# A change to a kernel

A Trainium2 kernel in Tile. Each change is traced through the code before it is run; then its result is given, and at the end why.

## The inputs

From the reference program:

~~~python
D_MODEL = 2048
BATCH = 1
SEQ = 512
DEPTH = 1
CTX_LEN = 256
GRID_W = 64
D_MIX = D_MODEL
D_SSD = D_MIX // 2
D_HYENA = D_MIX - D_SSD
SSD_HEAD_DIM = 64
SSD_HEADS = D_SSD // SSD_HEAD_DIM
SSD_GROUPS = 2
SSD_HPG = SSD_HEADS // SSD_GROUPS
SSD_STATE = 128
SSD_CONV = 3
SSD_CHUNK = 128
D_XBC = D_SSD + 2 * SSD_GROUPS * SSD_STATE
HY_SHORT = 3
HY_EMB = 33
HY_BANDS = (HY_EMB - 1) // 2
HY_ORDER = 64
HY_TARGET = 1e-2
HY_FAST_PCT = 0.3
HY_SLOW_PCT = 1.5
D_FF = -(-8 * D_MODEL // (3 * 256)) * 256
N_IN = D_SSD + D_XBC + 2 * SSD_HEADS + 3 * D_HYENA
RMS_EPS = 1e-6
POS_THETA = 10000.0
kernel_name = 'hymba_ssd_hyena_diffusion_block'
~~~

The reference program's inputs, by name, type and shape:

~~~text
x: float32 [1, 512, 2048]
c: float32 [1, 2048]
ctx: float32 [1, 256, 2048]
c_ctx: float32 [2048]
w_ada: float32 [1, 2048, 12288]
b_ada: float32 [1, 12288]
norm_mix_pre: float32 [1, 2048]
norm_mix_post: float32 [1, 2048]
norm_ffn_pre: float32 [1, 2048]
norm_ffn_post: float32 [1, 2048]
w_in: float32 [1, 2048, 5664]
ssd_conv_w: float32 [1, 3, 1536]
ssd_conv_b: float32 [1, 1536]
ssd_a_log: float32 [1, 2, 16]
ssd_dt_bias: float32 [1, 2, 16]
ssd_d: float32 [1, 16]
ssd_norm: float32 [1, 1024]
hy_conv_w: float32 [1, 3, 3072]
hy_conv_b: float32 [1, 3072]
hy_w1: float32 [1, 33, 64]
hy_b1: float32 [1, 64]
hy_w2: float32 [1, 64, 64]
hy_b2: float32 [1, 64]
hy_w3: float32 [1, 64, 64]
hy_b3: float32 [1, 64]
hy_w4: float32 [1, 64, 2048]
hy_freq: float32 [1, 64]
hy_bias: float32 [1, 1024]
w_out: float32 [1, 2048, 2048]
w_gate: float32 [1, 2048, 5632]
w_up: float32 [1, 2048, 5632]
w_down: float32 [1, 5632, 2048]
~~~

## The kernel

This version passes the check below. Parts that the changes do not touch are left out, as marked.

~~~python
from contextlib import ExitStack
import numpy as np
import concourse.bass as bass
import concourse.tile as tile
from concourse import mybir
from concourse._compat import with_exitstack
F32 = mybir.dt.float32
F32R = mybir.dt.float32r
BF16 = mybir.dt.bfloat16
AF = mybir.ActivationFunctionType
ALU = mybir.AluOpType
PSUM = bass.MemoryType.PSUM
DRAM = bass.MemoryType.DRAM
D = 2048
L = 512
LC = 256
KT = D // 128
NFF = 5632
# ... lines 19 to 24 stand in the diff
AX = 3
AH = 2
A0 = 2
AZ = 3
AW = 1
PC = 1.3
PX = 0.65
YC = 1
FG = 2
FP = 2
FQ = (1,)
YF = 5
YT = 2
PS = 1.6
# ... lines 39 to 41 left out
V_ADA = 0
# ... lines 43 to 45 left out
V_FPOST = 144
# ... lines 47 to 52 left out
V_N = 320
LE, GE, GT, LT = 0, 1, 2, 3
@with_exitstack
def block_kernel(ctx: ExitStack, tc: tile.TileContext, I: dict, out: bass.AP, dbg=None, stop=None):
    nc = tc.nc
    dbg = dbg or {}
    def pool(name, bufs=1, side="left", **kw):
        return tc.tile_pool(name=name, bufs=bufs, side=side, **kw)
    def act(o, i, f, bias=0.0, scale=1.0):
        nc.scalar.activation(out=o, in_=i, func=f, bias=bias, scale=scale)
    def stt(o, a, s, b, op0, op1):
        nc.vector.scalar_tensor_tensor(out=o, in0=a, scalar=s, in1=b, op0=op0, op1=op1)
    def tt(e, o, a, b, op):
        e.tensor_tensor(out=o, in0=a, in1=b, op=op)
    def mm(o, lhsT, rhs, start, stop):
        nc.tensor.matmul(o, lhsT, rhs, start=start, stop=stop)
    def dump(name, src):
        if name in dbg:
            nc.sync.dma_start(dbg[name], src)
    MUL, ADD, SUB, MAX, MIN = ALU.mult, ALU.add, ALU.subtract, ALU.max, ALU.min
    cst = ctx.enter_context(pool("cst"))
    big = ctx.enter_context(pool("big"))
    wp = ctx.enter_context(pool("wp"))
    acc_ps = ctx.enter_context(tc.tile_pool(name="acc_ps", bufs=4, space=PSUM))
# ... lines 77 to 83 stand in the diff
        return f"{s}_{uniq[0]}"
    def acc():
        return acc_ps.tile([128, 512], F32, tag="acc", name=nm("acc"))
    def aux():
        return aux_ps.tile([128, 512], F32, tag="aux", name=nm("aux"))
    ident = cst.tile([128, 128], F32, name="ident")
    ones = cst.tile([128, 128], F32, name="ones")
    nhalf = cst.tile([128, 4], F32, name="nhalf")
    vec = cst.tile([128, V_N], F32, name="vec")
    bc = cst.tile([128, 80], F32, name="bc")
    cc = cst.tile([128, KT, 2], F32, name="cc")
    mod = cst.tile([128, 8, 16], F32, name="mod")
    cst.tile([128, 40], F32, name="pad0")
    nc.gpsimd.memset(ones, 1.0)
# ... lines 98 to 105 stand in the diff
    credit = [0.0]
    def pump():
        credit[0] = min(credit[0] + pace[0], 4.0)
        while credit[0] >= 1 and (urgent or fillers):
            q = urgent or fillers
            try:
                next(q[0])
                credit[0] -= 1
            except StopIteration:
                q.pop(0)
    def drain(nxt=()):
        flush(nxt)
        while urgent or fillers:
            for _ in (urgent or fillers).pop(0):
                pass
    def wraw(ap):
        raw = wp.tile([128, 1024], F32, tag="raw", bufs=3, name=nm("raw"))
        n = ap.shape[-1]
        nc.sync.dma_start(raw[:, :n], ap)
        return raw
    def wload(ap, eng=nc.vector):
        raw = wraw(ap)
        n = ap.shape[-1]
        hi = wp.tile([128, 1024], F32R, tag="whi", bufs=3, name=nm("whi"))
        lo = wp.tile([128, 1024], F32R, tag="wlo", bufs=3, name=nm("wlo"))
        nc.scalar.copy(out=hi[:, :n], in_=raw[:, :n])
        tt(eng, lo[:, :n], raw[:, :n], hi[:, :n].bitcast(F32), SUB)
        return [(hi[:, o : min(o + 128, n)], lo[:, o : min(o + 128, n)]) for o in range(0, n, 128)]
    def wload_big(ap, q):
        raw = wraw(ap)
# ... lines 136 to 143 stand in the diff
    def split(hi, lo, src):
        nc.scalar.copy(out=hi, in_=src)
        tt(nc.vector, lo, src, hi.bitcast(F32), SUB)
    def mm3(o, wh, wl, xh, xl, first, last):
        mm(o, wh, xh, first, False)
        mm(o, wh, xl, False, False)
        mm(o, wl, xh, False, last)
    ahead, stash = [], []
    def push(w, body):
        if not isinstance(w, list):
            w = stash.pop(0) if stash else wload(w)
        ahead.append((w, body))
        if len(ahead) > 2:
            w, fn = ahead.pop(0)
            fn(w)
        return ahead[-1][0]
    def flush(nxt=()):
        nxt = list(nxt)
        while ahead or nxt:
            if nxt:
                stash.append(wload(nxt.pop(0)))
            if ahead:
                w, fn = ahead.pop(0)
                fn(w)
    def gemm(src, terms, c0, c1, then):
        n, job = len(terms), {}
        def body(half):
            def run(w):
                if half == 0:
                    job["p"] = acc()
                p = job["p"][:, : c1 - c0]
                for k8 in range(8):
                    k = half * 8 + k8
                    xh, xl = terms[k]
                    mm3(p, *w[k8], xh[:, c0:c1], xl[:, c0:c1], k == 0, k == n - 1)
                    if k8 % 4 == 3:
                        pump()
                if half == n // 8 - 1:
                    then(p)
            return run
        return [push(src[half], body(half)) for half in range(n // 8)]
    def ssq_add(pr, sq, nt, first, last):
        for t in range(nt):
            nc.tensor.matmul(pr[:, t : t + 1], sq[:, t * 128 : (t + 1) * 128], ones[:, 0:1],
                             start=first and t == 0, stop=last and t == nt - 1, skip_group_check=True)
    class Sumsq:
        def __init__(self, nt, acc=None, count=0):
            self.nt, self.n = nt, nt * 128
            self.acc, self.first, self.left, self.last = acc, True, count, []
        def add(self, src):
            self.left -= 1
            if self.first:
                self.first = False
                if self.acc is None:
                    self.acc = rsm.tile([128, 256], F32, tag="gs", bufs=2, name=nm("gs"))
                act(self.acc[:, : self.n], src, AF.Square)
                return
            sq = square(src, self.n)
            if self.left not in (0, 1):
                tt(nc.gpsimd, self.acc[:, : self.n], self.acc[:, : self.n], sq[:, : self.n], ADD)
            else:
                self.last.append(sq)
        def total(self):
            pr = aux()
            parts = [self.acc] + self.last
            for i, p in enumerate(parts):
                ssq_add(pr, p, self.nt, i == 0, i == len(parts) - 1)
            return pr
    def rstd_steps(sums, n, nt, dst):
        pr = sums.total()
        r4 = rsm.tile([128, 4], F32, tag="r4", name=nm("r4"))
        nc.vector.tensor_scalar(out=r4[:, :nt], in0=pr[:, :nt], scalar1=1.0 / n, scalar2=EPS, op0=MUL, op1=ADD)
        tt(nc.gpsimd, r4[:, :nt], r4[:, :nt], nhalf[:, :nt], ALU.pow)
        dg = rsm.tile([128, 4, 128], F32, tag="dg", name=nm("dg"))
        for t in range(nt):
            act(dg[:, t, :], ident, AF.Copy, scale=r4[:, t : t + 1])
# ... lines 220 to 223 left out
        nc.scalar.copy(out=dst, in_=pb[:, : nt * 128])
        yield
    def square(src, n):
        sq = rsm.tile([128, 512], F32, tag="sq", bufs=2, name=nm("sq"))
        act(sq[:, :n], src, AF.Square)
        return sq
    def pos_load(pl, pc_=None):
        pr_ = pl.tile([128, 8, 8], F32, name=nm("posr"))
        if pc_ is None:
            pc_ = pl.tile([128, 8, 64], F32, name=nm("posc"))
        nc.sync.dma_start(pr_, I["posr"])
        nc.sync.dma_start(pc_, I["posc"])
        return pr_, pc_
    def add_pos(eng, pos, o, xin, kt):
        if kt < 8:
            p = pos[0][:, kt, :].unsqueeze(2).broadcast_to([128, 8, 64])
        else:
            p = pos[1][:, kt - 8, :].unsqueeze(1).broadcast_to([128, 8, 64])
        tt(eng, o.rearrange("p (r c) -> p r c", r=8), xin.rearrange("p (r c) -> p r c", r=8), p, ADD)
    def modulated(hi, lo, xin, a, b, r, n):
        t = rsm.tile([128, 512], F32, tag="mt", bufs=2, name=nm("mt"))
        stt(t[:, :n], xin, a, r, MUL, MUL)
        act(hi, t[:, :n], AF.Identity, bias=b)
        stt(lo, t[:, :n], b, hi.bitcast(F32), ADD, SUB)
    def ada_steps(secs):
        for who, sec, slot in secs:
            for g in range(4):
                accv = wp.tile([128, 512], F32, tag="ada", name=nm("ada"))
                for pc in range(8):
                    raw = wraw(I["ada2"][sec - 1, g, pc])
                    for j in range(2):
                        kt = pc * 2 + j
                        w = raw[:, j * 512 : (j + 1) * 512]
# ... lines 257 to 259 left out
                        else:
                            stt(accv, w, cv, accv, MUL, ADD)
# ... lines 262 to 266 left out
                c0 = V_ADA + sec * 16 + g * 4
                tt(nc.vector, mod[:, slot, g * 4 : g * 4 + 4], pm[:, 0:4], vec[:, c0 : c0 + 4], ADD)
                yield
    ada_g = ada_steps([(0, 2, 4), (0, 3, 5), (0, 4, 6), (0, 5, 7)])
    def ada(n):
        for _ in range(n):
            next(ada_g, None)
    st_cm = pool("st", side="right")
    st = st_cm.__enter__()
    crow = st.tile([8, 512], F32, name="crow")
    nc.sync.dma_start(crow, I["crow"])
    nc.sync.dma_start(ident, I["ident"])
    pos = pos_load(st)
    xp = [st.tile([128, 4, 512], F32, name=f"xp{i}") for i in range(4)]
    for i in range(4):
        nc.sync.dma_start(xp[i], I["xT"][:, 4 * i : 4 * i + 4, :])
    nc.sync.dma_start(vec, I["vec"])
    rx = cst.tile([128, 512], F32, name="rx")
    cb = st.tile([128, 2, 2048], F32, name="cb")
    for w in range(2):
        for q in range(4):
            pb = aux()
            i = w * 4 + q
            mm(pb, ident[:8, i : i + 1].broadcast_to([8, 128]), crow, True, True)
            act(cb[:, w, q * 512 : (q + 1) * 512], pb, AF.Silu)
    wst = {}
    def start_gemm(k):
        for n, (wh, wl) in enumerate(wst.pop(k)):
            m = 128 if n < 5 else 32
            mm3(ps_start[n][:m], wh[:, :m], wl[:, :m], hh[k], hl[k], k == 0, k == KT - 1)
    def st_raw(ap):
        raw = st.tile([128, 1024], F32, tag="ada1", bufs=5, name=nm("ada1"))
        nc.sync.dma_start(raw, ap)
        return raw
    def st_wload(k):
        wst[k] = wload(I["w_start"][k], nc.gpsimd)
    axc = st.tile([128, 2, 16], F32, name="axc")
    psc = {}
    def scale_piece(g, pc):
        raw = st_raw(I["ada2"][0, g, pc])
        if pc == 0:
            psc[g] = aux()
        for j in range(2):
            kt = pc * 2 + j
            mm(psc[g][:2, :], cc[:, kt, :], raw[:, j * 512 : (j + 1) * 512], kt == 0, kt == KT - 1)
        if pc == 7:
            row = st.tile([2, 512], F32, tag="row", bufs=1, name=nm("row"))
            nc.scalar.copy(out=row, in_=psc[g][:2, :])
# ... lines 315 to 317 left out
            c0 = V_ADA + 16 + g * 4
            for w in range(2):
                tt(nc.vector, mod[:, 2 * w + 1, g * 4 : g * 4 + 4], pm[:, w : w + 8 : 2], vec[:, c0 : c0 + 4], ADD)
            stt(axc[:, 0, g * 4 : g * 4 + 4], mod[:, 1, g * 4 : g * 4 + 4], 1.0,
                vec[:, V_NPRE + g * 4 : V_NPRE + g * 4 + 4], ADD, MUL)
    def shift_piece(k):
        pt = st.tile([128, 2, 2], F32, tag="pt", bufs=3, name=nm("pt"))
        for half in range(2):
            raw = st_raw(I["ada1"][k, half])
            for w in range(2):
                jk = st.tile([128, 1024], BF16, tag="jk", bufs=1, name=nm("jk"))
                nc.vector.scalar_tensor_tensor(
                    out=jk, in0=raw, scalar=1.0, in1=cb[:, w, half * 1024 : (half + 1) * 1024], op0=MUL, op1=MUL,
                    accum_out=pt[:, w, half : half + 1])
        stt(mod[:, 0:4:2, k], pt[:, :, 0], vec[:, V_ADA + k : V_ADA + k + 1], pt[:, :, 1], ADD, ADD)
    class StartSum:
        def __init__(self):
            self.row, self.acc = aux(), st.tile([128, 512], F32, name="sx")
        def add(self, k, xk):
            if k == NSQ:
                act(self.acc, xk, AF.Square)
# ... lines 339 to 342 left out
            else:
                tt(nc.vector, self.acc, self.acc, sq, ADD)
        def total(self):
            mm(self.row[0:1, :], ones[:, 0:1], self.acc, NSQ == 0, True)
            row = st.tile([2, 512], F32, tag="row", bufs=1, name=nm("row"))
            nc.scalar.copy(out=row[0:1, :], in_=self.row[0:1, :])
# ... lines 349 to 362 left out
    for _ in r_steps:
# ... lines 364 to 434 left out
    def u_out(pv, px, j):
        v = hy1.tile([128, 512], F32, tag="hcv", bufs=3, name=nm("hv"))
        conv(v, pv, 512, V_HW, 24, V_HB, 16 + j)
        x1 = hy1.tile([128, 512], F32, tag="hcv", bufs=3, name=nm("hx1"))
# ... lines 439 to 481 left out
    nc.scalar.copy(out=dtT[:, 0:512], in_=ps_start[5][:32, :])
# ... lines 483 to 495 left out
    def xbc_done(j):
        def run(p):
            xbc_out(p, 512, j, BT[1] if j == 9 else None, place_x)
            ada(AX)
# ... lines 500 to 508 left out
    drain([I["w_dt"][0], I["w_dt"][1]])
# ... lines 510 to 519 left out
        nc.scalar.copy(out=dtT[:, 512:768], in_=p[:32, :])
# ... lines 521 to 537 left out
        act(e, e, AF.Exp, scale=-1.0)
# ... lines 539 to 552 left out
        for _ in range(4):
# ... lines 554 to 564 left out
    def cxbc_done(j):
        def run(p):
            xbc_out(p, 256, j, None, place_c)
# ... lines 568 to 571 left out
    drain([I["w_hy"][21, 0], I["w_hy"][21, 1]])
# ... lines 573 to 580 left out
    def states(td, B, g):
        ps = aux()
# ... lines 583 to 593 left out
    def ctx_states():
        prev = None
        for i in range(2):
            for g in range(2):
                for d in range(2):
# ... lines 599 to 603 left out
                    ps = states(t, Btc[:, c - 4, :], g)
# ... lines 605 to 611 left out
    drain([I["w_hy"][22, 0], I["w_hy"][22, 1]])
# ... lines 613 to 628 left out
    ah = sd.tile([128, 6, 32], F32R, name="ah")
    al = sd.tile([128, 6, 32], F32R, name="al")
# ... lines 631 to 639 left out
    def block_of(g, c, q4):
        ars = []
        for d in range(2):
            hi = of_heads(nc.gpsimd, f"arh{d}", 2 - d, F32R, ah.bitcast(F32), c, d, g, q4)
            lo = of_heads(nc.vector, f"arl{d}", 2 - d, F32R, al.bitcast(F32), c, d, g, q4)
# ... lines 645 to 653 left out
    def ssd():
        for g in range(2):
            seq = [3, 2, 1, 0, 1, 2, 3]
            ahead = []
# ... lines 658 to 664 left out
            for c in (3, 2, 1):
                ps = states(td, Bt[:, c, :], g)
# ... lines 667 to 672 left out
            for c in range(4):
                sl = slice(c * 128, (c + 1) * 128)
# ... lines 675 to 681 left out
                if c == 0:
                    block = block_of(g, 0, 0)
# ... lines 684 to 686 left out
                def diag(E, q4):
                    for r in range(4):
                        q = (q4 * 4 + r) * 64
                        nc.tensor.matmul(yd[:, q : q + 64], E[:, r, :], x[:, q : q + 64],
                                         start=q == 0, stop=q == 448, skip_group_check=True)
                for q4 in range(2):
                    ars, w = block
                    sg = aux()
                    for i, (d, ar) in enumerate(ars):
                        mm(sg, mr[:, d, :], ar, i == 0, i == 3)
                    if q4 == 0 or c < 3:
                        block = block_of(g, c + q4, 1 - q4)
                    E = sd.tile([128, 4, 128], F32, tag="E", bufs=2, name=nm("E"))
                    act(E.rearrange("p a b -> p (a b)"), sg, AF.Exp)
                    tt(nc.vector, E, E, sc.unsqueeze(1).broadcast_to([128, 4, 128]), MUL)
# ... lines 702 to 707 left out
                t1 = sd.tile([128, 512], F32, tag="t1", bufs=2, name=nm("t1"))
                t2 = sd.tile([128, 512], F32, tag="t2", bufs=1, name=nm("t2"))
                if c < 3:
                    td = xdd_of(x, c, 0, g)
                for d, H, t in ((0, Hf, t1), (1, Hb[c], t2)):
                    po = aux()
                    mm(po, CT[g][:, sl], H, True, True)
# ... lines 715 to 721 left out
                if c < 3:
                    ps = states(td, Bt[:, c, :], g)
                    Hn = sd.tile([128, 512], F32, tag="hf", bufs=2, name=nm("hf"))
                    advance(Hn, Hf, ps, c, 0, g)
                    Hf = Hn
                for _ in range(YT):
# ... lines 728 to 732 left out
                nc.scalar.copy(out=yt.rearrange("p a b -> p (a b)"), in_=pt)
                nc.sync.dma_start(ysd[g * 4 : g * 4 + 4, :, sl].rearrange("j p t -> p j t"), yt)
    fillers.append(ssd())
# ... lines 736 to 738 left out
    def x0_done(j):
        def run(p):
            x0 = hy1.tile([128, 512], F32, tag="hcv", bufs=3, name=nm("x0"))
            conv(x0, p, 512, V_HW, 24, V_HB, j)
            nc.sync.dma_start(x0d[j], x0)
            ada(A0)
        return run
    for j in range(8):
        gemm(I["w_hy"][j], hx, 0, 512, x0_done(j))
    drain([I["w_z"][0, 0], I["w_z"][0, 1]])
    for j in range(8):
        dump(f"ysT{j}", ysd[j])
    sd_cm.__exit__(None, None, None)
    hy1_cm.__exit__(None, None, None)
    sg_cm.__exit__(None, None, None)
    sp_cm.__exit__(None, None, None)
# ... lines 755 to 757 left out
    ysp = yst_cm.__enter__()
    ysT = [ysp.tile([128, 512], F32, name=f"ysT{j}") for j in range(8)]
    krd = dram.tile([4, 128, 9, 256], F32, name="krd")
    rn = rsm.tile([128, 8], F32, name="rn")
    fq_cm = pool("fq", side="right")
    fq = fq_cm.__enter__()
# ... lines 764 to 767 left out
    ml_cm = pool("ml", side="right")
    ml = ml_cm.__enter__()
    zp = ml.tile([33, 512], F32, name="zp")
    w1 = ml.tile([33, 64], F32, name="w1")
    w23 = ml.tile([64, 2, 64], F32, name="w23")
    hb = ml.tile([64, 4], F32, name="hb4")
# ... lines 774 to 781 left out
    def mlp():
        hin = zp
        for i in range(3):
            pm = aux()
            mm(pm[:64, :], w1 if i == 0 else w23[:, i - 1, :], hin, True, True)
            ag = ml.tile([64, 512], F32, tag="ag", name=nm("ag"))
            kq = ml.tile([64, 512], F32, tag="kq", name=nm("kq"))
# ... lines 789 to 791 left out
            nc.vector.tensor_scalar(out=kq, in0=kq, scalar1=MAGIC, scalar2=None, op0=SUB)
            for part in (C1, C2, C3):
                stt(ag, kq, -part, ag, MUL, ADD)
            nc.vector.tensor_scalar(out=ag, in0=ag, scalar1=PI, scalar2=-PI, op0=MIN, op1=MAX)
            hn = h3 if i == 2 else ml.tile([64, 512], F32, tag="hn", name=nm("hn"))
# ... lines 797 to 800 left out
    def z_tile(j):
        def run(p):
            sz = rsm.tile([128, 512], F32, tag="mt", bufs=2, name=nm("sz"))
            act(sz, p, AF.Silu)
            tt(nc.vector, ysT[j], ysT[j], sz, MUL)
            gs.add(ysT[j])
            ada(AZ)
        nc.sync.dma_start(ysT[j], ysd[j])
        gemm(I["w_z"][j], hx, 0, 512, run)
    fillers.append(mlp())
    z_tile(0)
    drain([I["w_z"][1, 0], I["w_z"][1, 1]])
    dump("h3", h3)
    ml_cm.__exit__(None, None, None)
    for t, n in ((tcos, "t_cos"), (tsin, "t_sin"), (tny, "t_ny")):
        nc.sync.dma_start(t, I[n])
    fw_cm = pool("fw", side="right")
    fw = fw_cm.__enter__()
    def filt():
        for q in range(4):
# ... lines 821 to 826 left out
            for t in range(4):
                ph = aux()
                mm(ph, h3[:, t * 128 : (t + 1) * 128], w4, True, True)
                tt(nc.vector, hw[:, t], ph.rearrange("p (d c) -> p d c", d=2),
                   win[:, t, :].unsqueeze(1).broadcast_to([128, 2, 256]), MUL)
                ab = fw.tile([128, 2, 256], F32, tag="ab", bufs=2, name=nm("ab"))
# ... lines 833 to 842 left out
            fd = fw.tile([128, 4, 256], F32, tag="fd", name=nm("fd"))
            tt(nc.vector, fs, hw[:, :, 0, :], hw[:, :, 1, :], ADD)
            tt(nc.vector, fd, hw[:, :, 0, :], hw[:, :, 1, :], SUB)
# ... lines 846 to 851 left out
            for dst, src, op in ((ce, fs, ADD), (co, fs, SUB), (se, fd, SUB), (so, fd, ADD)):
                tt(nc.vector, dst, src[:, 0:2, :], src[:, 2:4, :], op)
            nc.scalar.copy(out=c2, in_=ce[:, 0, :])
            nc.scalar.copy(out=c2[0:1, :], in_=co[0:1, 0, :])
            nc.scalar.copy(out=co[0:1, 0, :], in_=fs[0:1, 0, :])
            nc.scalar.copy(out=so[0:1, 0, :], in_=fd[0:1, 2, :])
# ... lines 858 to 860 left out
            for i in range(0, 9, 2):
                n = min(i + 2, 9) - i
                pk = aux()
                for u in range(i, i + n):
                    tab, m = (tcos, u) if u < 4 else (tsin, u - 4) if u < 8 else (tny, 0)
                    src = (ce, ce, co, co, se, se, so, so, ce)[u]
                    for t in range(2):
                        rhs = c2 if u == 1 and t == 0 else src[:, t, :]
                        mm(pk[:, (u - i) * 256 : (u - i + 1) * 256], tab[:, t, m * 128 : (m + 1) * 128], rhs, t == 0, t == 1)
                o = kr[:, i : i + n, :].rearrange("p a b -> p (a b)")
                if i % 4:
                    nc.scalar.copy(out=o, in_=pk[:, : n * 256])
                else:
                    nc.vector.tensor_copy(out=o, in_=pk[:, : n * 256])
                yield
            pn = aux()
            for jj in range(2):
                mm(pn[:, jj : jj + 1], asum[:, jj * 128 : (jj + 1) * 128], ones[:, 0:1], True, True)
            rq = rn[:, 2 * q : 2 * q + 2]
            nc.vector.tensor_scalar(out=rq, in0=pn[:, 0:2], scalar1=1e-6, scalar2=None, op0=ADD)
            nc.vector.reciprocal(out=rq, in_=rq)
            nc.sync.dma_start(krd[q], kr)
            dump(f"kr{q}", kr)
    fillers.append(filt())
    pace[0] = PF
# ... lines 886 to 893 stand in the diff
        stt(mlo[j], ysT[j], sn, mh[j].bitcast(F32), MUL, SUB)
    drain()
    urgent.append(rstd_steps(gs, D // 2, 4, rx))
    fw_cm.__exit__(None, None, None)
    fq_cm.__exit__(None, None, None)
    yst_cm.__exit__(None, None, None)
    yt_cm = pool("yt", side="right")
    ytp = yt_cm.__enter__()
    yTa = ytp.tile([128, 16, 512], F32, name="yTa")
    yT = [yTa[:, n, :] for n in range(16)]
    cn_cm = pool("cn", side="right")
    cn = cn_cm.__enter__()
    ucos = cn.tile([128, 6, 128], F32, name="ucos")
# ... lines 907 to 911 left out
    def chain():
        for q in range(4):
# ... lines 914 to 919 left out
            for m in range(4):
                pc = aux()
                for s, tab in ((0, ucos), (1, usin)):
                    parts = [(m, m ^ s)] if m < 2 else [(2 * m - 2, 0), (2 * m - 1, 1)]
                    for i, (b, d) in enumerate(parts):
                        mm(pc[:, s * 256 : (s + 1) * 256], tab[:, b, :], eo[:, s * 2 + d, :], i == 0, i == len(parts) - 1)
                tmp = cn.tile([128, 2, 256], F32, tag="tmp", bufs=2, name=nm("tmp"))
# ... lines 927 to 931 left out
                tt(nc.gpsimd, yr[:, m, :], yr[:, m, :], tmp[:, 0, :], SUB)
# ... lines 933 to 936 left out
            for _ in range(YC):
                yield
            for jj in range(2):
# ... lines 940 to 945 left out
                for s, (tab, src) in enumerate(((icos, yr), (isin, yi))):
                    for m, b, c, n in ((2, 2, 0, 2), (0, 0, s, 1), (1, 1, 1 - s, 1), (3, 4, 0, 2)):
                        c0 = s * 256 + c * 128
                        nc.tensor.matmul(
                            pp[:, c0 : c0 + n * 128], src[:, m, jj * 128 : (jj + 1) * 128],
                            tab[:, b : b + n, :].rearrange("p a b -> p (a b)"), start=m == 2, stop=m == 3,
                            skip_group_check=True)
                    if s == 0:
                        yield
                ps = cn.tile([128, 512], F32, tag="ps", name=nm("ps"))
                act(ps, pp, AF.Copy, scale=rn[:, j : j + 1])
                yy = cn.tile([128, 512], F32, tag="yy", name=nm("yy"))
                uv = cn.tile([128, 2, 2, 128], F32, tag="uv", name=nm("uv"))
                p4 = ps.rearrange("p (s d t) -> p s d t", s=2, d=2)
                for d, op in enumerate((ADD, SUB)):
                    tt(nc.gpsimd, uv[:, d], p4[:, :, 0, :], p4[:, :, 1, :], op)
                tt(nc.gpsimd, yy[:, 256:384], uv[:, 0, 0], uv[:, 0, 1], ADD)
                tt(nc.gpsimd, yy[:, 255:127:-1], uv[:, 0, 0], uv[:, 0, 1], SUB)
                tt(nc.gpsimd, yy[:, 511:383:-1], uv[:, 1, 0], uv[:, 1, 1], ADD)
                tt(nc.gpsimd, yy[:, 0:128], uv[:, 1, 0], uv[:, 1, 1], SUB)
                stt(yy, ut, vec[:, V_HBIAS + j : V_HBIAS + j + 1], yy, MUL, ADD)
                tt(nc.vector, yy, yy, x0, MUL)
                split(mh[8 + j], mlo[8 + j], yy)
                dump(f"yhy{j}", yy)
                yield
    fillers.append(chain())
    pace[0] = PC
    def y_first(n):
        def run(p):
            while urgent:
                for _ in urgent.pop(0):
                    pass
            tt(nc.vector, yT[n], p, rx, MUL)
            ada(AW)
        return run
    for n in range(16):
# ... lines 982 to 993 stand in the diff
    tt(nc.vector, gp, mod[:, 4, :], vec[:, V_NPOST : V_NPOST + 16], MUL)
    def xr_load():
        for k in range(KT):
            nc.sync.dma_start(xr[k], I["xT"][:, k, :])
            add_pos(nc.gpsimd, pos, xr[k], xr[k], k)
            yield
    fx = [None] * KT
    def junction(h, prs):
        sl = slice(h * 256, h * 256 + 256)
        yield from rstd_steps(prs, D, 2, rx[:, sl])
        pr2 = Sumsq(2, count=16)
        for k in range(KT):
# ... lines 1006 to 1018 stand in the diff
    pace[0] = PX
    stt(a2, mod[:, 6, :], 1.0, vec[:, V_FPRE : V_FPRE + 16], ADD, MUL)
    def y_second(n, h, prs, last):
        sl = slice(h * 256, h * 256 + 256)
        def run(p):
            tt(nc.vector, yT[n][:, sl], yT[n][:, sl], p, ADD)
            prs.add(yT[n][:, sl])
            if last:
                while fillers:
                    for _ in fillers.pop(0):
                        pass
                fillers.append(junction(h, prs))
                pace[0] = (PJ0, PJ1)[h]
        return run
    kept = {}
    order = [list(range(16)), [13, 14, 15, 9, 10, 11, 12] + list(range(9))]
    for h in range(2):
        prs = Sumsq(2, count=16)
        for n in order[h]:
            src = kept.get(n)
            if src is None:
                src = wload_big(I["w_out"][n, 1], n - 9) if 9 <= n < 13 else I["w_out"][n, 1]
            kept[n] = gemm([src], [(mh[8 + k], mlo[8 + k]) for k in range(8)], h * 256, h * 256 + 256,
                           y_second(n, h, prs, n == order[h][-1]))[0]
            if n < 9:
# ... lines 1044 to 1064 stand in the diff
        gate_up(i, 0, 256)
    drain(I["w_gate"][0])
# ... lines 1067 to 1079 stand in the diff
                n = q * 2 + s
                p = acc()[:, : c1 - c0]
# ... lines 1082 to 1108 stand in the diff
        sl = slice(h * 256, h * 256 + 256)
        prs = Sumsq(2, count=16)
        def run(n):
            prs.add(y2[n][:, sl])
            act(y2[n][:, sl], y2[n][:, sl], AF.Copy, scale=gp[:, n : n + 1])
            if n == 15:
                fillers.append(finish(h, prs))
        return run
    kept = [None] * 8
    for h in range(2):
        done = last_done(h)
        for q in range(8):
            if not h and q > 2:
# ... lines 1122 to 1130 stand in the diff
    om = (f(1.0) / (f(10000.0) ** (np.arange(q, dtype=f) / f(q)))).astype(f)
    def emb(n):
        a = (np.arange(n, dtype=f)[:, None] * om).astype(np.float64)
        return np.concatenate([np.sin(a), np.cos(a)], -1).astype(f)
    C = {}
    C["posr"] = emb(8).T.reshape(8, 128, 8).transpose(1, 0, 2)
    C["posc"] = emb(64).T.reshape(8, 128, 64).transpose(1, 0, 2)
    C["ident"] = np.eye(128, dtype=f)
    j, l = np.arange(128)[:, None], np.arange(128)[None, :]
    C["masks"] = np.stack([j <= l, j >= l, j > l, j < l], 1).astype(f)
    t = np.linspace(0.0, 1.0, L, dtype=f)
    w = (f(2.0 * np.pi) * np.arange(L, dtype=f) / f(L)).astype(f)
    fb = np.linspace(1e-4, 15, 16, dtype=f)
    a = (fb[:, None] * w[None, :]).astype(f).astype(np.float64)
    tm = np.concatenate([np.arange(257), np.arange(511, 256, -1)])
    C["zpos"] = np.concatenate([t[None], np.cos(a), -np.sin(a)], 0).astype(f)[:, tm]
    lo, hi = np.log(1e-2) / 1.5, np.log(1e-2) / 0.3
    deltas = np.abs(np.linspace(lo, hi, 1024, dtype=f))
    win = np.exp((-t[:, None] * deltas[None, :]).astype(np.float64)).astype(f)[tm]
    C["win"] = win.reshape(4, 128, 4, 256).transpose(2, 1, 0, 3)
    th = 2 * np.pi / 1024
# ... lines 1152 to 1154 left out
    C["t_cos"] = kt(np.cos(th * ((jj * m) % 1024)), 2)
    ts = np.sin(th * ((jj * m) % 1024))
    ts[0] = np.where(m[0] % 2 == 0, 0.0, np.where(m[0] % 4 == 1, 1.0, -1.0))
    C["t_sin"] = kt(ts, 2)
    ny = np.cos(th * ((jj * m[:, :128]) % 1024))
# ... lines 1160 to 1165 left out
    wt = np.full((512, 1), 1 / 512.0)
    wt[0] = 0.5 / 512
    for name, u in (("cos", uc), ("sin", us)):
        near, far = u[:, :128], u[:, :127:-1]
        odd = [x[lo : lo + 128] / 2 for lo in (256, 384) for x in (near + far, near - far)]
        blocks = np.stack([near[:128], near[128:256]] + odd, 0)
        w6 = np.stack([wt[lo : lo + 128] for lo in (0, 128, 256, 256, 384, 384)], 0)
# ... lines 1173 to 1175 left out
def _layout(a):
    f = np.float32
    a = {k: np.asarray(v, dtype=f) for k, v in a.items()}
    R = _constants()
# ... lines 1180 to 1184 left out
    R["xT"] = a["x"][0].T.reshape(KT, 128, L).transpose(1, 0, 2)
    R["ctxT"] = a["ctx"][0].T.reshape(KT, 128, LC).transpose(1, 0, 2)
    R["cc"] = np.stack([cols(a["c"][0]), cols(a["c_ctx"])], -1)
    wi = a["w_in"][0]
    z, xbc, dtw, hy = wi[:, :1024], wi[:, 1024:2560], wi[:, 2560:2592], wi[:, 2592:]
    R["w_z"], R["w_xbc"], R["w_hy"] = stat(z), stat(xbc[:, :1280]), stat(hy)
    R["w_dt"] = stat(np.concatenate([dtw, np.zeros((D, 96), f)], 1))[0]
    R["w_start"] = np.concatenate(
        [xbc[:, 1280:], xbc[:, 1024:1152], hy[:, 2048:2176], hy[:, 1024:1152], dtw], 1
    ).reshape(KT, 128, 672)
    wa = a["w_ada"][0]
    R["ada2"] = wa.reshape(8, 2, 128, 6, 4, 512).transpose(3, 4, 0, 2, 1, 5).reshape(6, 4, 8, 128, 1024)[1:]
    R["ada1"] = wa[:, :D].reshape(2, 1024, KT, 128).transpose(2, 0, 3, 1)
    R["crow"] = np.stack([a["c"][0], a["c_ctx"]]).reshape(8, 512)
    R["w_out"], R["w_gate"], R["w_up"] = stat(a["w_out"][0]), stat(a["w_gate"][0]), stat(a["w_up"][0])
    R["w_down"] = (
        a["w_down"][0].reshape(NCHUNK, 4, 128, 8, 2, 128).transpose(0, 3, 2, 4, 1, 5).reshape(NCHUNK, 8, 128, 1024)
    )
    R["vec"] = np.concatenate(
# ... lines 1204 to 1207 left out
    R["bc"] = np.tile(
        np.concatenate([a["ssd_dt_bias"][0].reshape(-1), a["ssd_a_log"][0].reshape(-1), a["ssd_d"][0]])[None], (128, 1))
    R["hy_w1"] = a["hy_w1"][0]
    R["hy_w23"] = np.stack([a["hy_w2"][0], a["hy_w3"][0]], 1)
    R["hy_b"] = np.stack([a["hy_b1"][0], a["hy_b2"][0], a["hy_b3"][0], a["hy_freq"][0]], 1)
    R["hy_w4"] = a["hy_w4"][0].reshape(64, 2, 4, 256).transpose(2, 0, 1, 3).reshape(4, 64, 512)
    return {k: np.ascontiguousarray(v, dtype=f) for k, v in R.items()}
def kernel(**inputs):
# ... lines 1216 to 1220 left out
    out = nc.dram_tensor("out_0_dram", (KT, 128, L), F32, kind="ExternalOutput").ap()
# ... lines 1222 to 1226 left out
~~~

## The check

Each version is built for the chip and then run in the instruction-level simulator with its race detector on. The run must end, and the outputs must be finite and agree with the reference within bounds. A version can fail by a data race, a semaphore race, a deadlock, NaN or inf, wrong values, a read of memory that it has not written, or a refusal by the build. The simulator fills memory that was never written with NaN and refuses most reads of bytes that still belong to an earlier tile. Tile gives a tile its slot at its first write; tiles of one tag take their slots in the order in which the code first writes them, while other ready work may be reordered; a deadlock over slots is found when the kernel is built.

## Change 1, to the kernel above

~~~diff
--- before.py
+++ after.py
@@ -19,6 +19,7 @@
 NCHUNK = NFF // 512
 EPS = 1e-6
 NA = 6
+NJ = NA // 2
 LEAD = 2
 NSQ = 0
 PF = 1.2
@@ -77,7 +78,8 @@
     aux_ps = ctx.enter_context(tc.tile_pool(name="aux_ps", bufs=4, space=PSUM))
     dram = ctx.enter_context(tc.tile_pool(name="dram", bufs=1, space=DRAM))
     rsm = ctx.enter_context(pool("rsm"))
-    rsm.tile([128, 16], F32, name="pad1")
+    rsm.tile([128, 64], F32, name="pad1")
+    wp.tile([128, 16], F32, name="pad2")
     uniq = [0]
     def nm(s):
         uniq[0] += 1
@@ -98,8 +100,10 @@
     nc.gpsimd.memset(nhalf, -0.5)
     nc.sync.dma_start(cc, I["cc"])
     act(cc, cc, AF.Silu)
-    hh = [big.tile([128, 520], F32R, tag=f"h{k}", name=f"hh{k}")[:, 0:512] for k in range(KT)]
-    hl = [big.tile([128, 520], F32R, tag=f"l{k}", name=f"hl{k}")[:, 0:512] for k in range(KT)]
+    def block(tag, name, o=16):
+        return big.tile([128, 576], F32R, tag=tag, name=name)[:, o : o + 512]
+    hh = [block(f"h{k}", f"hh{k}") for k in range(KT)]
+    hl = [block(f"l{k}", f"hl{k}") for k in range(KT)]
     hx = [(hh[k], hl[k]) for k in range(KT)]
     urgent, fillers = [], []
     pace = [0]
@@ -136,8 +140,8 @@
         parts = []
         for i in range(2):
             o = i * 512
-            hi = big.tile([128, 520], F32R, tag=f"h{q * 2 + i}", name=nm("bhi"))[:, 0:512]
-            lo = big.tile([128, 520], F32R, tag=f"l{q * 2 + i}", name=nm("blo"))[:, 0:512]
+            hi = block(f"h{q * 2 + i}", nm("bhi"))
+            lo = block(f"l{q * 2 + i}", nm("blo"))
             split(hi, lo, raw[:, o : o + 512])
             parts += [(hi[:, c : c + 128], lo[:, c : c + 128]) for c in range(0, 512, 128)]
         return parts
@@ -886,8 +890,8 @@
     for j in range(1, 8):
         z_tile(j)
     flush(I["w_out"][n, 0] for n in range(2))
-    mh = [big.tile([128, 520], F32R, tag=f"h{k}", name=f"mh{k}")[:, 0:512] for k in range(KT)]
-    mlo = [big.tile([128, 520], F32R, tag=f"l{k}", name=f"ml{k}")[:, 0:512] for k in range(KT)]
+    mh = [block(f"h{k}", f"mh{k}") for k in range(KT)]
+    mlo = [block(f"l{k}", f"ml{k}") for k in range(KT)]
     for j in range(8):
         sn = vec[:, V_SN + j : V_SN + j + 1]
         act(mh[j], ysT[j], AF.Copy, scale=sn)
@@ -982,12 +986,11 @@
         gemm([I["w_out"][n, 0]], [(mh[k], mlo[k]) for k in range(8)], 0, 512, y_first(n))
     drain([I["w_out"][0, 1], I["w_out"][1, 1]])
     cn_cm.__exit__(None, None, None)
-    fa_cm = pool("fa")
-    fa = fa_cm.__enter__()
+    x1d = dram.tile([16, 128, 512], F32, name="x1d")
+    hd = dram.tile([44, 128, 512], F32, name="hd")
     jn_cm = pool("jn", side="right")
     jn = jn_cm.__enter__()
-    posc = fa.tile([128, 520], F32, tag="ah", bufs=NA, name="posc")
-    pos = pos_load(jn, posc[:, 0:512].rearrange("p (k c) -> p k c", k=8))
+    pos = pos_load(jn)
     xr = [jn.tile([128, 512], F32, name=f"xr{k}") for k in range(KT)]
     gp = rsm.tile([128, 16], F32, name="gp")
     a2 = rsm.tile([128, 16], F32, name="a2")
@@ -1006,13 +1009,13 @@
             stt(yT[k][:, sl], yT[k][:, sl], gp[:, k : k + 1], rx[:, sl], MUL, MUL)
             tt(nc.vector if k % 2 else nc.gpsimd, yT[k][:, sl], yT[k][:, sl], xr[k][:, sl], ADD)
             pr2.add(yT[k][:, sl])
+            nc.sync.dma_start(x1d[k][:, sl], yT[k][:, sl])
             yield
         yield
         yield from rstd_steps(pr2, D, 2, rx[:, sl])
         for k in range(KT):
             if h == 0:
-                fx[k] = (big.tile([128, 520], F32R, tag=f"h{k}", name=f"fh{k}")[:, 0:512],
-                         big.tile([128, 520], F32R, tag=f"l{k}", name=f"fl{k}")[:, 0:512])
+                fx[k] = (block(f"h{k}", f"fh{k}", 0), block(f"l{k}", f"fl{k}", 0))
             modulated(fx[k][0][:, sl], fx[k][1][:, sl], yT[k][:, sl], a2[:, k : k + 1], mod[:, 5, k : k + 1], rx[:, sl], 256)
             yield
     fillers.append(xr_load())
@@ -1044,21 +1047,14 @@
                 del kept[n]
     for n in range(16):
         dump(f"y{n}", yT[n])
-    acts = {}
     def gate_up(i, c0, c1):
         n = c1 - c0
         pg = []
         def up_done(pu):
-            if i not in acts:
-                h = fa.tile([128, 520], F32R, tag="ah", bufs=NA, name=nm("ah"))[:, 0:512]
-                l = fa.tile([128, 520], F32R, tag="al", bufs=NA, name=nm("al"))[:, 0:512]
-                acts[i] = (h, l)
             sg = rsm.tile([128, 512], F32, tag="mt", bufs=2, name=nm("sg"))
             act(sg[:, :n], pg[0], AF.Silu)
             tt(nc.vector, sg[:, :n], sg[:, :n], pu, MUL)
-            split(acts[i][0][:, c0:c1], acts[i][1][:, c0:c1], sg[:, :n])
-            if n == 512:
-                ada(1)
+            nc.sync.dma_start(hd[i][:, c0:c1], sg[:, :n])
         gemm(I["w_gate"][i], fx, c0, c1, pg.append)
         gemm(I["w_up"][i], fx, c0, c1, up_done)
     for i in range(NA):
@@ -1067,13 +1063,208 @@
     for k in range(KT):
         dump(f"x1{k}", yT[k])
     jn_cm.__exit__(None, None, None)
-    ff_cm = pool("ff")
-    ff = ff_cm.__enter__()
-    y2a = ff.tile([128, 16, 512], F32, name="y2a")
-    y2 = [y2a[:, n, :] for n in range(16)]
+    yt_cm.__exit__(None, None, None)
+    gu_cm = pool("gu")
+    gu = gu_cm.__enter__()
+    tx = []
+    def sums_of_x():
+        for k in range(8):
+            xb = gu.tile([128, 4, 256], F32, tag="ra", bufs=4, name=nm("xb"))
+            tb = gu.tile([128, 4, 256], F32, tag="ra", bufs=4, name=nm("tb"))
+            for i, q in enumerate((k, k + 8)):
+                tt(nc.vector, xb[:, 2 * i : 2 * i + 2, :].rearrange("p a b -> p (a b)"),
+                   fx[q][0].bitcast(F32), fx[q][1].bitcast(F32), ADD)
+            yield
+            tt(nc.vector, tb[:, 0:4:2, :], xb[:, 1:4:2, :], xb[:, 0:2, :], SUB)
+            tt(nc.vector, tb[:, 1, :], xb[:, 3, :], tb[:, 0, :], SUB)
+            tt(nc.vector, tb[:, 3, :], tb[:, 1, :], xb[:, 2, :], SUB)
+            yield
+            th = gu.tile([128, 4, 256], F32R, tag=f"th{k}", name=f"th{k}")
+            tl = gu.tile([128, 4, 256], F32R, tag=f"tl{k}", name=f"tl{k}")
+            split(th, tl, tb)
+            tx.append((th, tl))
+            yield
+    fillers.append(sums_of_x())
     pace[0] = 1
     for i in range(NA):
         gate_up(i, 256, 512)
+    while fillers:
+        for _ in fillers.pop(0):
+            pass
+    def moving(j, k):
+        if j in (0, 1, 6):
+            q, o = ((k, 0), (k + 8, 0))[j] if j < 2 else (k + 8, 256)
+            return fx[q][0][:, o : o + 256], fx[q][1][:, o : o + 256]
+        b = {2: 2, 3: 0, 4: 1, 5: 3}[j]
+        return tx[k][0][:, b, :], tx[k][1][:, b, :]
+    late, pend = [], []
+    def feed(raw, body):
+        hi = wp.tile([128, 1024], F32R, tag="whi", bufs=3, name=nm("whi"))
+        lo = wp.tile([128, 1024], F32R, tag="wlo", bufs=3, name=nm("wlo"))
+        nc.scalar.copy(out=hi, in_=raw)
+        if pend:
+            pend.pop()()
+        pend.append(lambda: tt(nc.vector, lo, raw, hi.bitcast(F32), SUB))
+        for op in late:
+            op()
+        late.clear()
+        ahead.append(([(hi[:, c : c + 128], lo[:, c : c + 128]) for c in range(0, 1024, 128)], body))
+        if len(ahead) > 2:
+            w, fn = ahead.pop(0)
+            fn(w)
+    def quads():
+        for j in range(NJ, 22):
+            for mat in ("w_gate", "w_up"):
+                yield j, mat
+    def qload(tag, ap):
+        p, n = (gu, 4) if tag == "ra" else (wp, 3)
+        raw = p.tile([128, 1024], F32, tag=tag, bufs=n, name=nm("rq"))
+        nc.sync.dma_start(raw, ap)
+        return raw
+    gate = {}
+    def quad(j, mat, r11, r12, nxt):
+        src, m1, m2 = I[mat], 2 * j, 2 * j + 1
+        ps = {}
+        R = gu.tile([128, 4, 256], F32, tag="R", bufs=2, name=nm("R"))
+        def body(i):
+            def run(w):
+                if i in (0, 2, 4, 5):
+                    ps[i] = acc()
+                b, o = {0: (0, 0), 1: (0, 1), 2: (2, 0), 3: (2, 1), 4: (4, 0), 5: (5, 1), 6: (5, 0)}[i]
+                p = ps[b][:, o * 256 : o * 256 + 256]
+                for k in range(8):
+                    xh, xl = moving(i, k)
+                    wh, wl = w[k]
+                    nc.tensor.matmul(p, wh, xh, start=k == 0, stop=False, skip_group_check=True)
+                    nc.tensor.matmul(p, wh, xl, start=False, stop=False, skip_group_check=True)
+                    nc.tensor.matmul(p, wl, xh, start=False, stop=k == 7, skip_group_check=True)
+                if i == 4:
+                    late.append(early)
+                if i == 6:
+                    late.append(end)
+            return run
+        def early():
+            p12, p75, p6 = ps[0], ps[2], ps[4]
+            nc.scalar.copy(out=R[:, 0, :], in_=p12[:, 0:256])
+            tt(nc.vector, R[:, 0, :], p6[:, 0:256], R[:, 0, :], SUB)
+            tt(nc.vector, R[:, 2, :], R[:, 0, :], p75[:, 0:256], SUB)
+            tt(nc.vector, R[:, 1:4:2, :], R[:, 0:4:2, :], p75[:, 256:512].unsqueeze(1).broadcast_to([128, 2, 256]), ADD)
+            nc.scalar.copy(out=R[:, 0, :], in_=p12[:, 0:256])
+            tt(nc.vector, R[:, 0, :], R[:, 0, :], p12[:, 256:512], ADD)
+        def end():
+            tt(nc.vector, R[:, 1:3, :], R[:, 1:3, :], ps[5].rearrange("p (a b) -> p a b", a=2), SUB)
+            if mat == "w_gate":
+                act(R[:, 0, :], R[:, 0, :], AF.Silu)
+                act(R[:, 1, :], R[:, 1, :], AF.Silu, scale=-1.0)
+                act(R[:, 2:4, :], R[:, 2:4, :], AF.Silu)
+                gate[j] = R
+            else:
+                g = gate.pop(j)
+                tt(nc.vector, R[:, 0, :], R[:, 0, :], g[:, 0, :], MUL)
+                stt(R[:, 1, :], R[:, 1, :], -1.0, g[:, 1, :], MUL, MUL)
+                tt(nc.vector, R[:, 2:4, :], R[:, 2:4, :], g[:, 2:4, :], MUL)
+                nc.sync.dma_start(hd[m1 : m1 + 2].rearrange("m p t -> p m t"), R.rearrange("p (m a) b -> p m (a b)", m=2))
+        r21 = qload("raw", src[m2, 0])
+        r22 = qload("raw", src[m2, 1])
+        feed(r11, body(0))
+        feed(r12, body(1))
+        tt(nc.vector, r11, r11, r21, ADD)
+        feed(r11, body(2))
+        tt(nc.vector, r21, r21, r22, ADD)
+        feed(r21, body(3))
+        if nxt:
+            nxt.append(qload("ra", I[nxt[1]][2 * nxt[0], 0]))
+        tt(nc.vector, r11, r11, r22, ADD)
+        feed(r11, body(4))
+        if nxt:
+            nxt.append(qload("ra", I[nxt[1]][2 * nxt[0], 1]))
+        feed(r22, body(5))
+        tt(nc.vector, r11, r11, r12, ADD)
+        feed(r11, body(6))
+    todo = [list(q) for q in quads()]
+    todo[0] += [qload("ra", I[todo[0][1]][2 * todo[0][0], i]) for i in range(2)]
+    for n, q in enumerate(todo):
+        quad(*q, todo[n + 1] if n + 1 < len(todo) else None)
+    while pend:
+        pend.pop()()
+    first = [wload(I["w_down"][0, 0])]
+    for op in late:
+        op()
+    late.clear()
+    w, fn = ahead.pop(0)
+    fn(w)
+    first.append(wload(I["w_down"][1, 0]))
+    for op in late:
+        op()
+    late.clear()
+    w, fn = ahead.pop(0)
+    fn(w)
+    for op in late:
+        op()
+    late.clear()
+    stash.extend(first)
+    gu_cm.__exit__(None, None, None)
+    fd_cm = pool("fd")
+    fd = fd_cm.__enter__()
+    fd.tile([128, 16], F32, name="pad3")
+    y2_cm = pool("y2", side="right")
+    y2p = y2_cm.__enter__()
+    y2a = y2p.tile([128, 16, 512], F32, name="y2a")
+    y2 = [y2a[:, n, :] for n in range(16)]
+    NS = 10
+    acts = {}
+    def act_load(i):
+        raw = fd.tile([128, 2, 512], F32, tag="st", bufs=3, name=nm("st"))
+        nc.sync.dma_start(raw, hd[i : i + 2].rearrange("m p t -> p m t"))
+        for b in range(2):
+            s = (i + b) % (16 + NS)
+            if 8 <= s < 8 + NS:
+                h = fd.tile([128, 512], F32R, tag=f"ah{s}", name=nm("ah"))
+                l = fd.tile([128, 512], F32R, tag=f"al{s}", name=nm("al"))
+            else:
+                s = s if s < 8 else s - NS
+                h, l = block(f"h{s}", nm("ah")), block(f"l{s}", nm("al"))
+            split(h, l, raw[:, b, :])
+            acts[i + b] = (h, l)
+    def down_piece(c, q, ps, first, last, done):
+        def run(wt):
+            for s in range(2):
+                if first:
+                    ps.append(acc())
+                for k in range(4):
+                    ah, al = acts[c * 4 + k]
+                    mm3(ps[s], *wt[s * 4 + k], ah, al, first and k == 0, last and k == 3)
+                if last:
+                    done(q * 2 + s, ps[s])
+            pump()
+        push(I["w_down"][c, q], run)
+    def early_loads(i0, i1):
+        for i in range(i0, i1, 2):
+            act_load(i)
+            yield
+    for g, (ca, cb) in enumerate(((0, 5), (5, 10))):
+        def done(n, p, g=g):
+            if g == 0:
+                nc.scalar.copy(out=y2[n], in_=p)
+            else:
+                tt(nc.vector, y2[n], y2[n], p, ADD)
+        for q in range(8):
+            ps = []
+            if g == 0 and q == 6:
+                fillers.append(early_loads(20, 26))
+            if g == 1 and q == 6:
+                fillers.append(early_loads(40, 44))
+            for c in range(ca, cb):
+                if q == 0:
+                    for i in range(c * 4, c * 4 + 4, 2):
+                        if i not in acts:
+                            act_load(i)
+                if g == 0:
+                    ada(1)
+                down_piece(c, q, ps, c == ca, c == cb - 1, done)
+    drain([I["w_down"][NCHUNK - 1, 0], I["w_down"][NCHUNK - 1, 1]])
+    ada(1000)
+    tt(nc.vector, gp, mod[:, 7, :], vec[:, V_FPOST : V_FPOST + 16], MUL)
     def down(c, q, c0, c1, done, w=None):
         def run(wt):
             for s in range(2):
@@ -1082,27 +1273,22 @@
                 for k in range(4):
                     ah, al = acts[c * 4 + k]
                     mm3(p, *wt[s * 4 + k], ah[:, c0:c1], al[:, c0:c1], k == 0, k == 3)
-                if c == 0:
-                    nc.scalar.copy(out=y2[n][:, c0:c1], in_=p)
-                else:
-                    tt(nc.vector, y2[n][:, c0:c1], y2[n][:, c0:c1], p, ADD)
+                tt(nc.vector, y2[n][:, c0:c1], y2[n][:, c0:c1], p, ADD)
                 done(n)
                 pump()
         return push(I["w_down"][c, q] if w is None else w, run)
-    for c in range(NCHUNK):
-        for i in range(max(c * 4 + NA - 4, NA), min(c * 4 + NA, 44)):
-            gate_up(i, 0, 512)
-        for q in range(8 if c < NCHUNK - 1 else 0):
-            down(c, q, 0, 512, lambda n: None)
-    ada(1000)
-    tt(nc.vector, gp, mod[:, 7, :], vec[:, V_FPOST : V_FPOST + 16], MUL)
     def finish(h, prs):
         sl = slice(h * 256, h * 256 + 256)
+        x1 = [y2p.tile([128, FG, 256], F32, tag="x1", bufs=3, name=nm("x1"))]
+        nc.sync.dma_start(x1[0], x1d[0:FG, :, sl].rearrange("n p t -> p n t"))
         yield from rstd_steps(prs, D, 2, rx[:, sl])
         for n in range(0, 16, FG):
+            if n + FG < 16:
+                x1.append(y2p.tile([128, FG, 256], F32, tag="x1", bufs=3, name=nm("x1")))
+                nc.sync.dma_start(x1[-1], x1d[n + FG : n + 2 * FG, :, sl].rearrange("n p t -> p n t"))
             y = y2a[:, n : n + FG, sl]
             tt(nc.vector, y, y, rx[:, sl].unsqueeze(1).broadcast_to([128, FG, 256]), MUL)
-            tt(nc.gpsimd if n // FG % FP in FQ else nc.vector, y, y, yTa[:, n : n + FG, sl], ADD)
+            tt(nc.gpsimd if n // FG % FP in FQ else nc.vector, y, y, x1.pop(0), ADD)
             nc.sync.dma_start(out[n : n + FG, :, sl].rearrange("n p t -> p n t"), y)
             yield
     def last_done(h):
@@ -1122,9 +1308,8 @@
                 kept[q] = wload_big(I["w_down"][NCHUNK - 1, q], q - 3)
             kept[q] = down(NCHUNK - 1, q, h * 256, h * 256 + 256, done, kept[q])
     drain()
-    ff_cm.__exit__(None, None, None)
-    fa_cm.__exit__(None, None, None)
-    yt_cm.__exit__(None, None, None)
+    y2_cm.__exit__(None, None, None)
+    fd_cm.__exit__(None, None, None)
 def _constants():
     f = np.float32
     q = D // 4
~~~

### Trace

1. Hunks in order.
- Constants: `NJ = 3`.
- Pads: `pad1` grows to 256 B; `pad2` adds 64 B in `wp`.
- `block()` replaces `big` tiles of 520 columns with 576, sliced at 16 (at 0 for `fx`). It is used by `hh/hl`, `wload_big`, `mh/mlo`, `fx` and `act_load`.
- Pool `fa` goes; DRAM tiles `x1d` and `hd` come; `posc` moves into `jn`.
- The junction stores `x1d`; `gate_up` stores `hd` instead of filling `acts`.
- `yt` closes early; pool `gu` holds tags `ra` (4), `th/tl` (8 each) and `R` (2).
- `feed`/`quad` use seven products per 2x2 block, tags `raw/whi/wlo`, and four `acc` banks per quad.
- Pools `fd` and `y2`, `act_load`, `down_piece` over chunks 0..9; `down` keeps chunk 10; `finish` reads `x1d`.

2. Name check. `ssd` assigns `block = block_of(...)`, but only as its own local, and it calls no `block()`. The outer helper is intact. Slices 16:528 and 0:512 both lie within 576.

3. Products. From `sums_of_x`, xb = X11, X12, X21, X22. `tb[:, 0:4:2]` = xb1-xb0 and xb3-xb1, so tb0 = X12-X11 and tb2 = X22-X12. Then tb1 = X22-tb0 and tb3 = tb1-X21. The bodies give:
- 0: A11·X11 = a
- 1: A12·X21 = b
- 2: (A11+A21)·tb2 = c
- 3: (A21+A22)·tb0 = d
- 4: (A11+A21+A22)·tb1 = e
- 5: A22·tb3 = f
- 6: (A11+A12+A21+A22)·X22 = g

`moving(6, k)` returns `(k + 8, 256)`, which is X22.

4. Recombination. `early`: R0 = e-a, R2 = e-a-c, R1 = e-a+d, R3 = e-a-c+d, then R0 = a+b. `end` subtracts ps[5], whose halves are g (offset 0) and f (offset 1): R1 = e-a+d-g and R2 = e-a-c-f.
Test R1: A11 terms: e gives X22-X12+X11, -a gives -X11, -g gives -X22; the sum is -X12. A12 gives -X22. A21: X22-X12+X11, plus d's X12-X11, minus X22, is 0; A22 likewise. So R1 = -C12.
Test R2: A11: X22-X12+X11-X11-X22+X12 = 0. A21: X22-X12+X11-X22+X12 = X11. A22: tb1-tb3 = X21. So R2 = C21.
R3 adds d to e-a-c: A21 gives X12, and A22 gives tb1+tb0 = X22, so it is C22.
The negative sign of R1 is undone by `AF.Silu, scale=-1.0` in the gate and by `-1.0 ... MUL, MUL` in the up matrix. The values are right.

5. Can the deferred `lo` subtraction see a changed raw? `feed` pops the previous subtraction before returning. After `feed(r11, body(0))` comes `feed(r12, ...)`, which emits lo0 before `r11 += r21`. lo2 is emitted in `feed(r21)`, before `r11 += r22`. lo4 is emitted in `feed(r22)`, before `r11 += r12`. lo6 falls in the next quad's first feed, and r11's slot is refilled only after that quad's fourth feed. No raw changes between its hi copy and its lo subtraction.

6. Slots of `whi/wlo` (3). Feed n writes hi n and needs hi n-3, whose body ran in feed n-1. lo n is written in feed n+1 and read by the body in feed n+2. At the tail, bodies 5 and 6 hold two slots and `first` takes the third; the second `wload` follows body 5. No wait on later work exists.

7. `raw` and `ra`. A quad takes two `raw` of three; r22 takes the slot of the previous r21, last read by lo3. `ra` holds r11 and r12 of two quads, exactly four. `xb/tb` are finished because `while fillers` empties `sums_of_x` before `todo`. The first two feeds run the two bodies left from `gate_up(5, 256, 512)`, which complete `up_done`.

8. PSUM. `acc` has four banks and a quad takes four: ps[0], ps[2], ps[4], ps[5]. Body 4 runs at feed 6; `early` is emitted at the next quad's feed 0. Body 6 runs at feed 1, and `end` is emitted at feed 2 before that feed runs the next body 0. All four readers precede the next claim. Does `start=k == 0` of body 1 spoil body 0's half? The Trainium skill's PSUM page says the flag clears bits over the bank, not data, and body 0's accumulation is over. The same holds for bodies 2/3 and 5/6. The page also allows VectorE one PSUM tensor input; each `tt` here has one at most.

9. `R` (2 slots). Gate R lives to the up quad's `end`, emitted in the next quad; the following gate's `early` comes a quad later. The DMA of the up R is a tracked reader. `hd` rows 6..43 come from j = 3..21, and rows 0..5 from `gate_up` in both halves. Every row is written before `act_load`.

10. Activation slots: s = i % 26; 8..17 lie in `fd`, 18..25 map to h8..h15. Group 0 uses 0..19; early loads 20..25 take h10..h15, disjoint. In group 1, loading 26 happens after the push of (5, 0), which leaves (4, q7) and (5, q0) pending; rows 0..3 have been read by (0, q7). Row 28 reuses slot 2, and row 38 slots 12 and 13, read by chunk 3. Rows 40..43 land in slots 14..17, after chunk 4. Could `wload_big(…, q - 3)` overwrite live rows? It takes h0..h9 for q = 3..7; rows 40..43 sit in `fd`. It cannot.

11. `down_piece`: `ps` gains two banks at c = ca and is read at c = cb-1; the next q takes the other two. Group 0 copies, group 1 adds, chunk 10 adds. `stash` holds [0, 0] and [1, 0], the first two pushes; the `drain` arguments match chunk 10. `ada(1)` runs forty times against the 21 steps left, then `ada(1000)`, before `mod[:, 7, :]` is read.

12. `finish`: `x1` has two live tiles of three, sized [128, 2, 256] like `y`. `x1d` got both halves in `junction`, after the residual add. DRAM order rests on tracked DRAM tiles.

13. Space in bytes. big 32·2304 = 73,728; wp 12,288·3 + 2,048 + 64 = 38,976; rsm from printed tiles 12,720; cst 5,488: together 130,912. With gu (16,384 + 65,536 + 8,192) the total is 221,024. With fd 53,312 and y2 38,912 it is 223,136. The Trainium skill's SBUF page gives 229,376 active and about 212,992 after the descriptor scratch. Is that a refusal? The old code at the junction sums to 123,488 + 32,768 + 24,960 + 33,024 = 214,240 and built, so 212,992 is not the bound here. Under 229,376 there are 6,240 B spare. Unseen tiles in rsm or cst, and the earlier phases with about 7.4 KB more, cannot be totalled. This stays open as the main risk.

14. Pool nesting: jn, then yt close on the right; gu closes before fd opens; y2 and fd close at the end. The last `end` is emitted before `gu_cm.__exit__`. This closes.

15. Weighing: algebra, slots, banks and lifetimes close. The riskiest new access is `wload_big` on h0..h9 beside rows 40..43, closed by `if 8 <= s < 8 + NS`. Space is the one unproved point. The forecast is a pass.

Verdict before the run: it passes the check (chance of passing: 77 in 100).

### Result

The version passed the check. It also gave the right result on a Trainium2 chip.

## Why change 1 passed

A near version read memory that it had not written, or went out of bounds:

~~~text
RuntimeError: Attempt to read data for sbuf tensor y2a_19400 (id: 2523) accessed memory that's potentially conflicting with
  - R_2760_19100 (line 1128, id: 2500)
~~~

From that version to this one:

~~~diff
--- before.py
+++ after.py
@@ -1244,5 +1244,5 @@
             yield
     for g, (ca, cb) in enumerate(((0, 5), (5, 10))):
-        def done(n, p):
+        def done(n, p, g=g):
             if g == 0:
                 nc.scalar.copy(out=y2[n], in_=p)
~~~

The easiest place to break is the deferred call of `done`. `push` runs a piece only when `len(ahead) > 2`, so when group 0's loop ends, (3, 7) and (4, 7) still wait. Pushing (5, 0) runs (3, 7); pushing (6, 0) runs (4, 7), which is `last` and calls `done` for n = 14 and 15. By then the loop variable `g` is 1.

`def done(n, p, g=g)` fixes 0 at definition, so these calls take `nc.scalar.copy(out=y2[n], in_=p)`, the first write of those columns. Group 1 then adds to written data. Python's late binding of a free variable decides the case; that follows from the code.

Without `g=g`, both calls take `tt(nc.vector, y2[n], y2[n], p, ADD)` and read columns that nothing wrote. The message agrees: a read of `y2a_19400` conflicts with `R_2760_19100`, a tile of the closed pool `gu`. It does not name n, so 14 or 15 is likely, from the trips. Group 0's pieces for q = 0 to 6 finish while `g` is still 0.

Elsewhere the seven products recombine correctly, and each reader of the four `acc` banks is issued before the next claim.

The trace in hindsight. The forecast was right, but its reasons missed the riskiest line. Step 11 wrote "Group 0 copies, group 1 adds", true here, without asking which `g` a delayed call sees, although step 10 had noted (4, q7) still pending in group 1.

Step 15 is false in "Space is the one unproved point": the binding of `g` was unproved too, and the near version fails on it.

The recounted totals stand: 130,912, 221,024, 223,136 and 214,240 bytes. The pass settles the space doubt of step 13, which rested on left-out tiles. Step 2's "it calls no `block()`" partly rested on left-out lines of `ssd`. The algebra of steps 3 and 4 recounts correctly.

To carry over. When a change defines a callback inside a loop and hands it to a queue that runs it later, run the loop boundary by hand and check whether each loop variable is bound at definition or read at the call, above all where it chooses between a first write and an accumulate.
